# A change to a kernel

A Trainium2 kernel in Tile. Each change is traced through the code before it is run; then its result is given, and at the end why.

## The inputs

From the reference program:

~~~python
D_MODEL = 1024
BATCH = 1
SEQ = 1024
DEPTH = 2
DEC_BATCH = 8
DEC_SEQ = 4
PAST_LEN = 2048
PAGE_SIZE = 128
N_A_LAYERS = DEPTH // 2
N_B_LAYERS = DEPTH - N_A_LAYERS
POOL_WINDOWS = (2, 4, 8, 16)
N_POOL_GROUPS = len(POOL_WINDOWS)
POOL_CH = D_MODEL // N_POOL_GROUPS
POOL_BUF = max(POOL_WINDOWS) - 1
HEAD_DIM = 64
ATTN_WINDOWS = (128, 512, 2048)
ATTN_DILATIONS = (1, 4, 16)
N_ATTN_GROUPS = len(ATTN_WINDOWS)
KV_PER_GROUP = 2
Q_PER_KV = 3
HEADS_PER_GROUP = KV_PER_GROUP * Q_PER_KV
N_Q_HEADS = N_ATTN_GROUPS * HEADS_PER_GROUP
N_KV_HEADS = N_ATTN_GROUPS * KV_PER_GROUP
Q_WIDTH = N_Q_HEADS * HEAD_DIM
KV_WIDTH = N_KV_HEADS * HEAD_DIM
KV_WINDOW = max(ATTN_WINDOWS)
Q_BLOCK = 128
ROPE_THETA = 10000.0
D_FF = 4 * D_MODEL
EPS = 1e-6
kernel_name = "yoco_pool_dilated_swa_decoder_step"
_drawn_inputs = setup_inputs
def setup_inputs(seed: int = 0) -> dict:
    key = jax.random.key(seed)
    ks = jax.random.split(key, 14)
    f32 = jnp.float32
    kv_buf = min(KV_WINDOW, PAST_LEN)
    nrm = lambda k, s: jax.random.normal(k, s, f32)
    return {
        "x_prompt": nrm(ks[0], (BATCH, SEQ, D_MODEL)),
        "x_sample": nrm(ks[1], (DEC_BATCH, DEC_SEQ, D_MODEL)),
        "cache_pool": nrm(ks[2], (N_A_LAYERS, DEC_BATCH, POOL_BUF, D_MODEL)),
        "cache_k": nrm(ks[3], (DEC_BATCH, kv_buf, N_KV_HEADS, HEAD_DIM)),
        "cache_v": nrm(ks[4], (DEC_BATCH, kv_buf, N_KV_HEADS, HEAD_DIM)),
        "norm_gains": 1.0 + 0.05 * nrm(ks[5], (DEPTH, 4, D_MODEL)),
        "kv_norm_gain": 1.0 + 0.05 * nrm(ks[6], (D_MODEL,)),
        "w_pool": nrm(ks[7], (N_A_LAYERS, N_POOL_GROUPS, POOL_CH, POOL_CH)) * POOL_CH ** -0.5,
        "pool_scale": 1.0 + 0.1 * nrm(ks[8], (N_A_LAYERS, D_MODEL)),
        "w_q": nrm(ks[9], (N_B_LAYERS, D_MODEL, Q_WIDTH)) * D_MODEL ** -0.5,
        "w_o": nrm(ks[10], (N_B_LAYERS, Q_WIDTH, D_MODEL)) * Q_WIDTH ** -0.5,
        "w_kv": nrm(ks[11], (D_MODEL, 2 * KV_WIDTH)) * D_MODEL ** -0.5,
        "w_up": nrm(ks[12], (DEPTH, D_MODEL, D_FF)) * D_MODEL ** -0.5,
        "w_down": nrm(ks[13], (DEPTH, D_FF, D_MODEL)) * D_FF ** -0.5,
    }
def setup_inputs(seed=0):
    import zlib
    import numpy as np
    out = dict(_drawn_inputs(seed))
    spreads = {}
    factors = {}
    for name, (base, spread) in spreads.items():
        noise = np.random.default_rng([zlib.crc32(name.encode()), seed]).standard_normal(out[name].shape)
        drawn = base * np.exp(spread * noise) if base else spread * noise
        out[name] = __import__('jax').numpy.asarray(drawn.astype(out[name].dtype))
    for name, factor in factors.items():
        out[name] = (out[name] * factor).astype(out[name].dtype)
    return out
~~~

## The kernel

This version passes the check below. Parts that the changes do not touch are left out, as marked.

~~~python
from contextlib import ExitStack
import numpy as np
import concourse.bass as bass
import concourse.tile as tile
from concourse import mybir
F32 = mybir.dt.float32
F32R = mybir.dt.float32r
AF = mybir.ActivationFunctionType
OP = mybir.AluOpType
AX = mybir.AxisListType
PSUM = bass.MemoryType.PSUM
NA, NB, TT = 544, 512, 1056
HN = (NA, NB)
PC = ((0, 0, 272), (0, 272, 272), (1, 0, 512))
EPS = 1e-6
NEG = -1e30
SCL = 0.125
POOLW = (2, 4, 8, 16)
FG = (1, 4, 16)
C_CORR, C_DM, C_DMN, C_SMP, C_SMN, C_M1, C_M2, C_SM0, C_SEL, C_ID, C_BM, C_END = (
    0, 128, 136, 138, 142, 270, 526, 782, 910, 1294, 1422, 1806)
def wf(ap):
    return ap.bitcast(F32)
class Kern:
    def __init__(self, ctx, tc, h):
        self.ctx, self.tc, self.nc, self.h = ctx, tc, tc.nc, h
        nc = self.nc
        self.xp = ctx.enter_context(tc.tile_pool(name="xp", bufs=1))
        self.cp = ctx.enter_context(tc.tile_pool(name="cp", bufs=1))
        self.rawp = ctx.enter_context(tc.tile_pool(name="rawp", bufs=2))
        self.wp = ctx.enter_context(tc.tile_pool(name="wp", bufs=3))
        self.wq, self.wn, self.gpool, self.ahead, self.wmod = None, 0, True, 300, 4
        self.rp = ctx.enter_context(tc.tile_pool(name="rp", bufs=3))
        self.paux = ctx.enter_context(tc.tile_pool(name="paux", bufs=1, space=PSUM))
        self.pmm = ctx.enter_context(tc.tile_pool(name="pmm", bufs=3, space=PSUM))
        self.naux = self.aux
        self.xres = [tc.dram_tile([128, 8, n], F32, name=f"xres{i}") for i, n in enumerate(HN)]
        nc.scalar.preload_act_table_set("natural_log_exp_and_others")
    def pool(self, st, name, **k):
        return st.enter_context(self.tc.tile_pool(name=name, reuse_waits="tile", **k))
    def mm(self, i=1):
        return (self.pmm if i else self.pma).tile([128, 512], F32, name="mm")
    def aux(self):
        return self.paux.tile([128, 512], F32, name="aux")
    def t(self, dt=F32):
        return self.tp.tile([128, NA], dt, name="t", bufs=3)
    def acc(self):
        return self.tp.tile([128, NA], F32, name="acc", bufs=2)
    def rt(self):
        return self.rp.tile([128, NA], F32, name="r")
    def first(self):
        return self.tc.high_priority()
    def mm3(self, ps, w, c, a, b, first, last):
        nc = self.nc
        c = slice(c * 128, c * 128 + 128)
        nc.tensor.matmul(out=ps, lhsT=w[0][:, c], rhs=a, start=first, stop=False)
        nc.tensor.matmul(out=ps, lhsT=w[0][:, c], rhs=b, start=False, stop=False)
        nc.tensor.matmul(out=ps, lhsT=w[1][:, c], rhs=a, start=False, stop=last)
    def split(self, hi, lo, src, eng=None):
        nc = self.nc
        nc.scalar.activation(out=hi, in_=src, func=AF.Copy)
        (eng or nc.vector).tensor_tensor(out=lo, in0=src, in1=wf(hi), op=OP.subtract)
    def load_w(self, src, gain=None):
        nc = self.nc
        self.wn += 1
        pool = self.wq if self.wq is not None and self.wn % self.wmod == 0 else self.wp
        with self.tc.high_priority(offset=self.ahead):
            r = self.rawp.tile([128, 1024], F32, name="raw")
            nc.sync.dma_start(out=r, in_=src)
            wh = pool.tile([128, 1024], F32R, name="wh")
            wl = pool.tile([128, 1024], F32R, name="wl")
            if gain and not self.gpool:
                for k in range(8):
                    c = slice(k * 128, k * 128 + 128)
                    nc.scalar.activation(out=r[:, c], in_=r[:, c], func=AF.Copy, scale=self.gcol(gain[0][1], k))
                gain = None
            for (c0, c1), g in gain or []:
                v = r.rearrange("p (k c) -> p k c", k=8)[:, :, c0:c1]
                nc.gpsimd.tensor_tensor(
                    out=v, in0=v, in1=self.gn[:, g * 8:g * 8 + 8].unsqueeze(2).to_broadcast([128, 8, c1 - c0]), op=OP.mult)
            self.split(wh, wl, r)
        return wh, wl
    def gcol(self, j, k):
        return self.gn[:, j * 8 + k:j * 8 + k + 1]
    def consts(self):
        nc, h = self.nc, self.h
        self.gn = self.cp.tile([128, 96], F32, name="gn")
        nc.scalar.dma_start(out=self.gn, in_=h["gains"])
        o = self.cp.tile([128, 128], F32, name="ones32")
        nc.vector.memset(o, 1.0)
        self.ones32 = o
        self.ones = self.cp.tile([128, 128], F32R, name="ones")
        nc.vector.tensor_copy(out=self.ones, in_=o)
        self.psg = self.cp.tile([128, 8], F32, name="psg")
        nc.vector.tensor_tensor(out=self.psg, in0=self.gn[:, 72:80], in1=self.gn[:, 8:16], op=OP.mult)
    def rstd(self, out, acc, i, rs2=None, rs4=None):
        with self.first():
            self.rstd_(out, acc, i, rs2, rs4)
    def rstd_(self, out, acc, i, rs2, rs4):
        nc = self.nc
        n = HN[i]
        if not isinstance(acc, list):
            hi, lo = self.t(F32R), self.t(F32R)
            self.split(hi[:, :n], lo[:, :n], acc)
        d = self.t()[:, :n]
        for j, (o, w) in enumerate(self.pieces(i)):
            if isinstance(acc, list):
                ps = acc[j]
            else:
                ps = self.naux()[:, :w]
                nc.tensor.matmul(out=ps, lhsT=self.ones, rhs=hi[:, o:o + w], start=True, stop=False)
                nc.tensor.matmul(out=ps, lhsT=self.ones, rhs=lo[:, o:o + w], start=False, stop=True)
            if rs4 is None:
                nc.vector.tensor_scalar(d[:, o:o + w], ps, 1.0 / 1024, EPS, op0=OP.mult, op1=OP.add)
            else:
                nc.vector.scalar_tensor_tensor(out=d[:, o:o + w], in0=ps, scalar=1.0 / 1024, in1=rs4[:, o:o + w],
                                               op0=OP.mult, op1=OP.mult)
        if rs4 is not None:
            nc.vector.tensor_scalar(d, d, EPS, None, op0=OP.add)
        r, t = self.t()[:, :n], self.t()[:, :n]
        nc.scalar.activation(out=r, in_=d, func=AF.Ln)
        nc.scalar.activation(out=r, in_=r, func=AF.Exp, scale=-0.5)
        nc.scalar.activation(out=t, in_=r, func=AF.Square)
        if rs2 is not None:
            nc.vector.tensor_tensor(out=r, in0=r, in1=rs2, op=OP.mult)
        nc.vector.scalar_tensor_tensor(out=t, in0=t, scalar=-0.5, in1=d, op0=OP.mult, op1=OP.mult)
        nc.vector.scalar_tensor_tensor(out=out[:, :n], in0=t, scalar=1.5, in1=r, op0=OP.add, op1=OP.mult)
    def sumsq(self, acc, src, n, k, scale=1.0, eng=None):
        nc = self.nc
        if k == 0:
            nc.scalar.activation(out=acc, in_=src, func=AF.Square, scale=scale)
        else:
            s = self.t()[:, :n]
            nc.scalar.activation(out=s, in_=src, func=AF.Square, scale=scale)
            (eng or nc.gpsimd).tensor_tensor(out=acc, in0=acc, in1=s, op=OP.add)
    def pesum(self, src, i, pool, scale=None):
        nc = self.nc
        ps = [pool.tile([128, 512], F32, name="sum")[:, :w] for _, w in self.pieces(i)]
        for k in range(8):
            s = self.t()[:, :HN[i]]
            nc.scalar.activation(out=s, in_=src(k), func=AF.Square, scale=1.0 if scale is None else scale(k))
            for j, (o, w) in enumerate(self.pieces(i)):
                nc.tensor.matmul(out=ps[j], lhsT=self.ones32, rhs=s[:, o:o + w], start=k == 0, stop=k == 7)
        return ps
    def pieces(self, i):
        return ((0, 272), (272, 272)) if i == 0 else ((0, 512),)
    def layer0(self, st):
        nc, h, tc = self.nc, self.h, self.tc
        X = self.X = [None, None]
        XL = self.XL = [None, None]
        pa = self.pool(st, "l0a", bufs=1)
        pb = self.pool(st, "l0b", bufs=1, side="right")
        pq = self.pool(st, "l0q", bufs=2, space=PSUM, side="right")
        self.tp = self.pool(st, "l0t", bufs=3, side="right")
        x0 = [pa.tile([128, 8, NA], F32, name="x0a"), None]
        mix = [pa.tile([128, 8, NA], F32, name="mixa"), None]
        x0[1] = pb.tile([128, 8, NB], F32, name="x0b")
        def load_x(i):
            for k in range(0, 8, 2):
                nc.sync.dma_start(out=x0[i][:, k:k + 2, :], in_=h[f"x{i}"][:, k:k + 2, :])
        load_x(0)
        self.consts()
        cc = pb.tile([128, 128], F32, name="cc")
        nc.scalar.dma_start(out=cc, in_=h["cst"][:, :128])
        smp = self.xp.tile([128, 4256], F32, name="xl0")
        ext, *se = (smp[:, o:o + 152 * k].rearrange("p (k b t) -> p k b t", k=k, b=8)
                    for o, k in ((0, 8), (1216, 8), (2432, 6), (3344, 4), (3952, 2)))
        new = ext[:, :, :, 15:19]
        nc.sync.dma_start(out=smp[:, :1216], in_=h["cpool"].rearrange("p k b t -> p (k b t)"))
        self.ahead = -60
        wu = [self.load_w(h["wpool"][u]) for u in range(2)]
        self.ahead = 300
        load_x(1)
        U = [self.xp.tile([128, 8, 528], F32, name=f"xh{i}") for i in (0, 1)]
        mix[1] = self.xp.tile([128, 8, NB], F32, name="xl1")
        nc.gpsimd.memset(U[0][:, :, 0:16], 0.0)
        rsu = [None, None]
        def norm(i):
            rsu[i] = self.cp.tile([128, NA], F32, name=f"rs{i}")[:, :HN[i]]
            self.rstd(rsu[i], self.pesum(lambda k: x0[i][:, k, :], i, pq), i)
        def mixer(i):
            n = HN[i]
            rs = rsu[i]
            if i == 1:
                nc.gpsimd.tensor_copy(out=U[1][:, :, 0:16], in_=U[0][:, :, 512:528])
            def unorm(g):
                for k in (2 * g, 2 * g + 1):
                    nc.vector.scalar_tensor_tensor(out=U[i][:, k, 16:528], in0=x0[i][:, k, :512],
                                                   scalar=self.gcol(0, k), in1=rs[:, :512], op0=OP.mult, op1=OP.mult)
            def window(g):
                w = POOLW[g]
                eng = nc.gpsimd if g == 3 else nc.vector
                ks = slice(2 * g, 2 * g + 2)
                cur, d, lo = U[i][:, ks, :], 1, 0
                while d < w:
                    s = pb.tile([128, 2, 528], F32, name="s" if g < 3 else "s3", bufs=2)
                    lo += d
                    eng.tensor_tensor(out=s[:, :, lo:528], in0=cur[:, :, lo:528], in1=cur[:, :, lo - d:528 - d], op=OP.add)
                    cur, d = s, 2 * d
                if i == 0:
                    cv = cc[:, g * 32:g * 32 + 32].rearrange("p (k t) -> p k t", k=2)
                    eng.tensor_tensor(out=cur[:, :, 16:32], in0=cur[:, :, 16:32], in1=cv, op=OP.mult)
                return cur
            def samples():
                b8 = lambda a: a.rearrange("p (b t) -> p b t", b=8)
                for k in range(8):
                    nc.vector.scalar_tensor_tensor(out=new[:, k], in0=b8(x0[0][:, k, 512:]), scalar=self.gcol(0, k),
                                                   in1=b8(rs[:, 512:NA]), op0=OP.mult, op1=OP.mult)
                cur, d, lo, pd = ext, 1, 0, []
                for g in range(4):
                    s = se[g]
                    lo += d
                    nc.gpsimd.tensor_tensor(out=s[:, :, :, lo:19], in0=cur[:, :, :, lo:19], in1=cur[:, :, :, lo - d:19 - d], op=OP.add)
                    cur, d = s[:, 2:], 2 * d
                    pd.append(s[:, 0:2])
                return pd
            def sdiff(g, e):
                pd = pb.tile([128, 2, 32], F32, name="pds")
                for k in range(2):
                    nc.vector.scalar_tensor_tensor(
                        out=pd[:, k, :].rearrange("p (b t) -> p b t", b=8), in0=e[:, k, :, 15:19], scalar=1.0 / POOLW[g],
                        in1=new[:, 2 * g + k], op0=OP.mult, op1=OP.subtract)
                return pd
            def product(g, cur):
                w = POOLW[g]
                ph = pb.tile([128, 2, NA], F32R, name="ph", bufs=2)
                pl = pb.tile([128, 2, NA], F32R, name="pl", bufs=2)
                pd = cur[:, :, 16:528]
                nc.vector.scalar_tensor_tensor(out=pd, in0=pd, scalar=1.0 / w, in1=U[i][:, 2 * g:2 * g + 2, 16:528],
                                               op0=OP.mult, op1=OP.subtract)
                self.split(ph[:, :, :512], pl[:, :, :512], pd, eng=nc.gpsimd if i == 1 and g > 1 else None)
                if i == 0:
                    self.split(ph[:, :, 512:], pl[:, :, 512:], sdiff(g, sd[g]))
                for mo in range(2):
                    m = 2 * g + mo
                    for o, wd in self.pieces(i):
                        ps = self.mm(i)[:, :wd]
                        for ki in range(2):
                            self.mm3(ps, wu[g // 2], (g % 2) * 4 + ki * 2 + mo, ph[:, ki, o:o + wd], pl[:, ki, o:o + wd],
                                     ki == 0, ki == 1)
                        nc.scalar.activation(out=mix[i][:, m, o:o + wd], in_=ps, func=AF.Copy)
            sd = samples() if i == 0 else None
            unorm(3)
            c3 = window(3)
            for g in range(3):
                unorm(g)
                product(g, window(g))
            product(3, c3)
            if i == 0:
                for k in range(8):
                    nc.sync.dma_start(out=h["pool_s"][:, k], in_=ext[:, k, :, 4:19])
            else:
                nc.sync.dma_start(out=h["pool_p"], in_=U[1][:, :, 513:528])
        def update(i):
            n = HN[i]
            F = self.acc()
            self.rstd(F, self.pesum(lambda m: mix[i][:, m, :], i, pq, scale=lambda m: self.gcol(9, m)), i)
            X[i] = self.xp.tile([128, 8, HN[i]], F32R, name=f"xh{i}")
            XL[i] = self.xp.tile([128, 8, HN[i]], F32R, name=f"xl{i}")
            for m in range(8):
                t = mix[i][:, m, :]
                nc.vector.scalar_tensor_tensor(out=t, in0=t, scalar=self.psg[:, m:m + 1], in1=F[:, :n], op0=OP.mult, op1=OP.mult)
                nc.vector.tensor_tensor(out=x0[i][:, m, :], in0=x0[i][:, m, :], in1=t, op=OP.add)
                nc.scalar.activation(out=X[i][:, m, :], in_=x0[i][:, m, :], func=AF.Copy)
                if i == 0:
                    self.lo_part(i, m, x0)
            if i == 1:
                for m in range(8):
                    self.lo_part(i, m, x0)
        norm(0)
        mixer(0)
        update(0)
        norm(1)
        mixer(1)
        update(1)
        for i in (0, 1):
            self.rs[i] = self.cp.tile([128, NA], F32, name=f"rs{i}")[:, :HN[i]]
            for m in range(8):
                self.sumsq(self.rs[i], x0[i][:, m, :], HN[i], m)
    def lo_part(self, i, m, x0):
        nc = self.nc
        (nc.gpsimd if m % 2 else nc.vector).tensor_tensor(out=self.XL[i][:, m, :], in0=x0[i][:, m, :],
                                                          in1=wf(self.X[i][:, m, :]), op=OP.subtract)
    def mlp(self, l, st, ls, le, pools=None):
        nc, h, tc = self.nc, self.h, self.tc
        X, XL = self.X, self.XL
        ha, ya, wq, xt = pools or self.mlp_pools(l, st)
        yb = self.pool(st, f"yb{l}", bufs=1, side="right")
        self.tp = self.pool(st, f"t{l}", bufs=3, side="right")
        hb = self.pool(st, f"hb{l}", bufs=4, side="right")
        hp, yp = (ha, hb), (ya, yb)
        y, rs2 = [None, None], [None, None]
        wm = h["wmlp"][l]
        H = {}
        def up(w, hh, pc):
            i, o, n = pc
            ps = self.mm(i)[:, :n]
            for k in range(8):
                self.mm3(ps, w, k, X[i][:, k, o:o + n], XL[i][:, k, o:o + n], k == 0, k == 7)
            with self.first():
                r = self.rt()[:, :n]
                nc.scalar.activation(out=r, in_=ps, func=AF.Relu)
                nc.scalar.activation(out=r, in_=r, func=AF.Square)
                self.split(hh[0][:, o:o + n], hh[1][:, o:o + n], r)
        def down(w, c, m, pc):
            i, o, n = pc
            ps = self.mm(i)[:, :n]
            for k in range(4):
                hh = H[c, k, i]
                self.mm3(ps, w, m % 2 * 4 + k, hh[0][:, o:o + n], hh[1][:, o:o + n], k == 0, k == 3)
            ys = y[i][:, m, o:o + n]
            with self.first():
                if c == 0:
                    nc.vector.tensor_copy(out=ys, in_=ps)
                else:
                    nc.vector.tensor_tensor(out=ys, in0=ps, in1=ys, op=OP.add)
        def half(i):
            return [pc for pc in PC if pc[0] == i]
        def ups(c, halves):
            for f in range(4):
                w = self.load_w(wm[c, f], [((0, 128), 4 * l + 2)])
                for i in halves:
                    H[c, f, i] = [hp[i].tile([128, HN[i]], F32R, name=f"h{j}{i}") for j in range(2)]
                    for pc in half(i):
                        up(w, H[c, f, i], pc)
        def downs(c, halves, after=None):
            for i in halves:
                if y[i] is None:
                    y[i] = yp[i].tile([128, 8, HN[i]], F32, name=f"y{i}")
            for m in range(8):
                w = self.load_w(wm[c, 4 + m // 2]) if m % 2 == 0 else w
                for pc in PC:
                    if pc[0] in halves:
                        down(w, c, m, pc)
                if after:
                    after(m)
        for i in (0, 1):
            for c in range(ls):
                self.gpool = l > 0 or i + c > 0
                ups(c, (i,))
                downs(c, (i,))
        self.wq, self.gpool, self.wmod = wq, True, 4
        for i in (0, 1):
            if l == 0:
                self.rstd(self.rs[i], self.rs[i], i)
            rs2[i] = yp[i].tile([128, HN[i]], F32, name=f"rs2{i}")
            nc.gpsimd.tensor_tensor(out=rs2[i], in0=self.rs[i], in1=self.rs[i], op=OP.mult)
            nc.gpsimd.tensor_tensor(out=self.rs[i], in0=rs2[i], in1=rs2[i], op=OP.mult)
        for c in range(ls, 8 - le):
            ups(c, (0, 1))
            downs(c, (0, 1))
        self.wq, self.gpool = None, False
        self.naux = lambda: self.mm(0)
        for i in (0, 1):
            n = HN[i]
            for c in range(8 - le, 8):
                ups(c, (i,))
                if c < 7:
                    downs(c, (i,))
            xs = []
            for m in range(8):
                xs.append(ha.tile([128, 512], F32, name=f"h{m % 2}0") if i else xt.tile([128, NA], F32, name="xt"))
                nc.gpsimd.tensor_tensor(out=xs[m], in0=wf(XL[i][:, m, :]), in1=wf(X[i][:, m, :]), op=OP.add)
            acc = self.acc()[:, :n]
            def after(m):
                with self.first():
                    self.sumsq(acc, y[i][:, m, :], n, m, eng=nc.vector)
            downs(7, (i,), after)
            F = self.acc()
            self.rstd(F, acc, i, rs2=rs2[i], rs4=self.rs[i])
            self.residual(i, [y[i][:, m, :] for m in range(8)], F[:, :n], 4 * l + 3,
                          xs, l, y[i])
            if l == 0:
                self.xnorm(i, [y[i][:, m, :] for m in range(8)])
        self.naux = self.aux
    def mlp_pools(self, l, st):
        return [self.pool(st, f"{n}{l}", bufs=b) for n, b in (("ha", 5), ("ya", 1), ("wq", 1), ("xt", 2))]
    def residual(self, i, y, F, g, x, where, whole=None):
        nc, h = self.nc, self.h
        X, XL = self.X[i], self.XL[i]
        for m in range(8):
            t = y[m]
            nc.vector.scalar_tensor_tensor(out=t, in0=t, scalar=self.gcol(g, m), in1=F, op0=OP.mult, op1=OP.mult)
            nc.vector.tensor_tensor(out=t, in0=t, in1=x[m], op=OP.add)
            if where == 1:
                nc.sync.dma_start(out=h[f"y{i}"][:, m, :], in_=t)
            else:
                self.split(X[:, m, :], XL[:, m, :], t, eng=nc.gpsimd if m < 7 else None)
        if where == 0:
            nc.gpsimd.dma_start(out=self.xres[i], in_=whole)
    def xnorm(self, i, y):
        n = HN[i]
        acc = self.acc()[:, :n]
        for m in range(8):
            self.sumsq(acc, y[m], n, m, eng=self.nc.vector)
        self.rs[i] = self.cp.tile([128, NA], F32, name=f"rs{i}")[:, :n]
        self.rstd(self.rs[i], acc, i)
    def attention(self, sm):
        nc, h, tc = self.nc, self.h, self.tc
        X, XL = self.X, self.XL
        s0, s1, sp, sj = ExitStack(), ExitStack(), ExitStack(), ExitStack()
        pq = self.pool(s1, "atq", bufs=2)
        self.pk = self.pool(s1, "atk", bufs=3)
        self.idn = self.pk.tile([128, 128], F32, name="idn", bufs=1)
        nc.sync.dma_start(out=self.idn, in_=h["cst"][:, C_ID:C_ID + 128])
        cst = self.pk.tile([128, 512], F32, name="acst", bufs=1)
        nc.sync.dma_start(out=cst[:, :512], in_=h["cst"][:, C_M1:C_M1 + 512])
        self.mask = (cst[:, 0:256], cst[:, 256:512])
        pa = self.pool(sp, "atp", bufs=1)
        self.ap = self.pool(s1, "at0", bufs=1, side="right")
        pb = self.pb = self.pool(s1, "at1", bufs=1, side="right")
        p2 = self.p2 = self.pool(sj, "at2", bufs=1, side="right")
        p2.tile([128, 64], F32, name="pad")
# ... lines 414 to 416 left out
        C, S = [None, None], [None, None]
        for i in (0, 1):
            c0 = (0, NA)[i]
            with tc.high_priority(offset=0 if i else 2000):
                for T, nm in ((C, "cos"), (S, "sin")):
                    T[i] = (pa if i else pc0).tile([128, HN[i]], F32, name=f"{nm}{i}")
# ... lines 423 to 426 left out
        def proj_v(g, i):
            F = FG[g]
# ... lines 429 to 443 left out
            V = self.V[g, i] = self.pk.tile([128, 4, 2, 128], F32R, name="V")
# ... lines 445 to 450 left out
            if i == 0:
                ps = self.mm()
                nc.tensor.transpose(ps[:32, :128], vs[:, 512:NA], self.idn)
                self.VN[g] = p2.tile([32, 128], F32, name="VN", bufs=2)
                nc.scalar.activation(out=self.VN[g], in_=ps[:32, :128], func=AF.Copy)
        def proj(g, kv, i):
            F = FG[g]
            if kv == 0:
                if (g, i) not in self.V:
                    proj_v(g, i)
                if i == 0:
                    self.QF[g] = p2.tile([128, 2, 4, 2, 3, 4], F32, name="QF", bufs=2)
                    nc.gpsimd.memset(self.QF[g], 0.0)
                    self.KN[g] = p2.tile([128, 32], F32, name="KN", bufs=2)
# ... lines 465 to 467 left out
            if i == 0:
                self.K[g, kv] = self.pk.tile([128, 2, 1024], F32R, name="K")
            K = self.K[g, kv]
            ar = pa.tile([128, NA], F32, name="ar")
            br = pa.tile([128, NA], F32, name="br")
# ... lines 473 to 499 left out
            for z, r in (("a", ar), ("b", br)):
                hi = pa.tile([128, 512], F32R, name=z + "h")
# ... lines 502 to 505 left out
            QS = self.QS[g, kv, i] = pq.tile([128, 3, 512], F32R, name="QS")
            for z in range(2):
                for y in range(2):
                    src = ab[z][y]
                    p = y * 64 + z * 32
                    for r in range(3):
                        nc.sync.dma_start(out=wf(QS[p:p + 32, r, :]), in_=wf(src[r * 32:r * 32 + 32, :]))
                    kd = K[:, y, i * 512:i * 512 + 512] if g == 0 else \
                        K[:, y, :].rearrange("p (b h i) -> p b h i", b=4, h=2)[:, :, i, :]
                    ks = src[96:128, :] if g == 0 else src[96:128, :].rearrange("p (b i) -> p b i", b=4)
                    for rep in range(2):
                        p = rep * 64 + z * 32
                        nc.sync.dma_start(out=wf(kd[p:p + 32]), in_=wf(ks))
            if i == 0:
                for z, rr in ((0, ar), (1, br)):
                    p = kv * 64 + z * 32
                    for r in range(3):
                        nc.scalar.activation(out=self.QF[g][p:p + 32, :, :, kv, r, :],
                                             in_=rr[r * 32:r * 32 + 32, 512:].rearrange("p (a b i) -> p a b i", a=2, b=4),
                                             func=AF.Copy)
                    nc.scalar.activation(out=self.KN[g][p:p + 32, :], in_=rr[96:128, 512:], func=AF.Copy)
        self.gpool = True
        sets = [(g, kv) for g in range(3) for kv in range(2)]
        for j, (g, kv) in enumerate(sets):
            proj(g, kv, 0)
            self.att(g, kv, 0)
# ... lines 532 to 538 left out
        sj.close()
        pc = self.pool(sj, "at3", bufs=1, side="right")
        self.ONH = {}
        proj(2, 0, 1)
        proj(2, 1, 1)
        sp.close()
        with tc.high_priority(offset=tc.cur_priority - now):
# ... lines 546 to 560 left out
    def att(self, g, kv, i):
        nc, h, pb = self.nc, self.h, self.pb
        F = FG[g]
        if kv == 0:
            self.ST[g, i] = self.ap.tile([128, 4, 2, 6], F32, name=f"ST{g}{i}")
        st = self.ST[g, i]
        QS, KA, KB = self.QS[g, kv, i], self.K[g, kv][:, 0, :], self.K[g, kv][:, 1, :]
        mask = self.mask[1 if g == 2 else 0]
        for b in range(4):
# ... lines 570 to 582 left out
            S = self.pS.tile([128, 2, 2, 256], F32, name="S")
            P = pb.tile([128, 3, 256], F32, name="P", bufs=2)
# ... lines 585 to 593 left out
            nm = pb.tile([128, 3], F32, name="nm", bufs=3)
# ... lines 595 to 598 left out
            PT = self.pS.tile([128, 2, 512], F32, name="PT")
# ... lines 600 to 603 left out
            hi = pb.tile([128, 2, 384], F32R, name="PTh")
            lo = pb.tile([128, 2, 384], F32R, name="PTl")
# ... lines 606 to 612 left out
            og = pb.tile([128, 384], F32, name="og", bufs=2)
# ... lines 614 to 617 left out
    def sample_consts(self):
        nc, h, pb, cp = self.nc, self.h, self.p2, self.ap
        c2 = pb.tile([128, 270], F32, name="c2")
        nc.sync.dma_start(out=c2[:, :142], in_=h["cst"][:, C_DM:C_DM + 142])
        nc.sync.dma_start(out=c2[:, 142:270], in_=h["cst"][:, C_SM0:C_SM0 + 128])
        self.scon = (c2[:96, 0:8], c2[:96, 8:10], c2[:96, 10:14],
                     c2[:96, 14:142].rearrange("p (m b n) -> p m b n", m=2, b=2), c2[:96, 142:270])
        self.ms = cp.tile([128, 2, 3], F32, name="ms")
        self.ls = cp.tile([128, 2, 3], F32, name="ls")
        self.QZ = pb.tile([128, 4, 96], F32, name="QZ")
        nc.gpsimd.memset(self.QZ, 0.0)
        self.OS = {}
    def samples(self, g):
        nc, h, pb, p2 = self.nc, self.h, self.pb, self.p2
        DM, DMN, SMP, SMN, SM0 = self.scon
        ms, ls, OS, QZ = self.ms, self.ls, self.OS, self.QZ
        if 1:
# ... lines 635 to 637 left out
            for bg in range(2):
                for b in range(4):
                    nc.gpsimd.tensor_copy(out=QZ[:, b, b * 24:b * 24 + 24], in_=qf[:, bg, b * 24:b * 24 + 24])
                S = self.pS.tile([128, 2, 2, 256], F32, name="S").rearrange("p a b c -> p a (b c)")
                for b in range(4):
                    kt = p2.tile([128, 512], F32, name="kv", bufs=2)
# ... lines 644 to 646 left out
                P = pb.tile([128, 768], F32, name="P", bufs=2)[:96]
                mx = p2.tile([128, 2], F32, name="mx", bufs=2)[:96]
# ... lines 649 to 660 left out
                nm = p2.tile([128, 1], F32, name="nms", bufs=2)[:96]
# ... lines 662 to 664 left out
                PT = self.pS.tile([128, 2, 512], F32, name="PT")
# ... lines 666 to 668 left out
                pt = pb.tile([128, 2, 384], F32, name="PTh")
# ... lines 670 to 672 left out
                for f in range(nph):
                    vt = p2.tile([128, 512], F32, name="kv", bufs=2)
# ... lines 675 to 678 left out
                ex = pb.tile([128, 768], F32, name="P", bufs=2)[:96, :640].rearrange("p (c d) -> p c d", c=10)
# ... lines 680 to 683 left out
                os = OS[g, bg] = p2.tile([128, 64], F32, name=f"os{g}{bg}")
# ... lines 685 to 687 left out
        self.ONS = self.ap.tile([128, 9, 32], F32, name="ons")
        for bg in range(2):
            M = p2.tile([128, 4], F32, name="M", bufs=2)[:96]
# ... lines 691 to 708 left out
    def joint(self, i, pc):
        nc, h = self.nc, self.h
        if i == 0:
            self.sel = pc.tile([128, 384], F32R, name="sel")
# ... lines 713 to 716 left out
        hx, lx = (self.xp.tile([128, 8, n], F32R, name=f"x{z}{i}") for z in "hl")
        if i == 0:
            self.ONH[0, 8] = [self.cp.tile([128, NA], F32R, name=f"rs{j}") for j in range(2)]
            self.ONH[1, 8] = [self.wp.tile([128, 1024], F32R, name=f"w{z}")[:, :512] for z in "hl"]
# ... lines 721 to 725 left out
        def jn():
            turn[0] ^= 1
            t = self.pS.tile([128, 2, 512], F32, name="PT") if turn[0] else \
                self.pS.tile([128, 2, 2, 256], F32, name="S").rearrange("p a b c -> p a (b c)")
            return t[:, 0, :], t[:, 1, :]
        m, l = [], []
        for g in range(3):
            F = FG[g]
            l.append(pc.tile([128, 512], F32, name=f"jl{g}")[:6])
            m.append(pc.tile([128, 512], F32, name=f"jm{g}")[:6])
# ... lines 736 to 740 left out
        M = pc.tile([128, 512], F32, name="jM")[:6]
# ... lines 742 to 751 left out
        for g in range(3):
            F = FG[g]
# ... lines 754 to 756 left out
            al = pc.tile([128, 512], F32R, name=f"jl{g}")
# ... lines 758 to 761 left out
            for r in range(3):
# ... lines 763 to 765 left out
                O = self.rt()
# ... lines 767 to 777 left out
    def wo(self, i, py):
        nc, h = self.nc, self.h
        n = HN[i]
        acc = self.acc()[:, :n]
        w, ys = {}, []
        for m in range(8):
# ... lines 784 to 786 left out
            y = py[m > 4 if i == 0 else m < 3].tile([128, NA], F32, name="yt")[:, :n]
            pcs = self.pieces(i)
            pss = [None, None]
            for step in range(9 + 3 * (len(pcs) - 1)):
                for j, (o, wd) in enumerate(pcs):
                    k = step - 3 * j
                    if 0 <= k < 9:
                        tt = m * 9 + k
                        if k == 0:
                            pss[j] = self.mm()[:, :wd]
                        hi, lo = self.ONH[i, k]
                        self.mm3(pss[j], w[tt // 8], tt % 8, hi[:, o:o + wd], lo[:, o:o + wd], k == 0, k == 8)
                        if k == 8:
                            with self.first():
                                nc.scalar.activation(out=y[:, o:o + wd], in_=pss[j], func=AF.Copy)
            self.sumsq(acc, y, n, m)
            ys.append(y)
        F = self.acc()
        self.rstd(F, acc, i)
        self.X[i] = self.xp.tile([128, 8, n], F32R, name=f"xh{i}")
        self.XL[i] = self.xp.tile([128, 8, n], F32R, name=f"xl{i}")
        xs = []
        for m in range(8):
            xs.append(self.rt()[:, :n])
            nc.sync.dma_start(out=xs[m], in_=self.xres[i][:, m, :])
        self.residual(i, ys, F[:, :n], 5, xs, 2)
        self.xnorm(i, ys)
def consts_np():
    c = np.zeros((128, C_END), np.float32)
    for g, w in enumerate(POOLW):
        t = np.arange(16)
        c[:, g * 32:g * 32 + 32] = np.tile(w / np.minimum(w, t + 1), 2)[None]
    q = np.arange(96)
    b4, kv, i4 = q // 24, q // 12 % 2, q % 4
    blk = np.arange(8)
    c[:96, C_DM:C_DM + 8] = (blk[None] // 2 == b4[:, None]) & (blk[None] % 2 == kv[:, None])
    c[:96, C_DMN:C_DMN + 2] = np.arange(2)[None] == kv[:, None]
    c[:96, C_SMP:C_SMP + 4] = np.where(np.arange(4)[None] == i4[:, None], 0, NEG)
    n = np.arange(32)
    for m in range(2):
        for bg in range(2):
            same = n[None] // 4 == bg * 4 + b4[:, None]
            ok = n[None] % 4 <= i4[:, None] if m == 0 else n[None] % 4 == i4[:, None]
            o = C_SMN + (m * 2 + bg) * 32
            c[:96, o:o + 32] = np.where(same & ok, 0, NEG)
    i, j = np.arange(128)[:, None], np.arange(128)[None]
    c[:, C_M1:C_M1 + 128] = np.where(j >= i, 0, NEG)
    c[:, C_M1 + 128:C_M1 + 256] = np.where(j <= i, 0, NEG)
    c[:, C_M2:C_M2 + 128] = np.where(j // 32 == i // 32, 0, NEG)
    c[:, C_M2 + 128:C_M2 + 256] = np.where((j // 32 == i // 32) & (j <= i), 0, NEG)
    c[:96, C_SM0:C_SM0 + 128] = np.where(j >= i4[:, None], 0, NEG)
    p = np.arange(128)
    for r in range(3):
        for hd in range(6):
            for base in (0, 32):
                c[base + hd, C_SEL + r * 128:C_SEL + r * 128 + 128] = hd == p // 64 * 3 + r
    c[:, C_ID:C_ID + 128] = np.eye(128)
    c[:, C_BM:C_BM + 384] = (np.arange(96)[None] // 24 == np.arange(4)[:, None]).reshape(1, 384)
    return c
def rope_np():
    inv = (10000.0 ** (-np.arange(0, 64, 2) / 64)).astype(np.float32)
    pos = np.concatenate([np.arange(512), np.tile(2048 + np.arange(4), 8), np.arange(512, 1024)]).astype(np.float32)
    ang = (inv[:, None] * pos[None, :]).astype(np.float32).astype(np.float64)
    f = lambda a: np.tile(a.astype(np.float32), (4, 1))
    return f(np.cos(ang)), f(np.sin(ang))
# ... lines 852 to 854 left out
    xs, xp = I["x_sample"].reshape(32, 1024), I["x_prompt"][0]
# ... lines 856 to 865 left out
    wq, wkv = I["w_q"][0], I["w_kv"]
    tiles = []
# ... lines 868 to 882 left out
        for g, base, st in ((1, 1536, 4), (2, 0, 16)):
# ... lines 884 to 895 left out
OUTS = {"y0": (128, 8, NA), "y1": (128, 8, NB), "pool_p": (128, 8, 15), "pool_s": (128, 8, 8, 15),
# ... lines 897 to 916 left out
        k.rs = [None, None]
# ... lines 918 to 930 left out
def _dump(self):
    nc = self.nc
    for i in (0, 1):
        for nm, t in (("dh", self.X[i]), ("dl", self.XL[i])):
            nc.sync.dma_start(out=self.h[f"{nm}{i}"], in_=wf(t))
Kern.dump = _dump
def kernel(**inputs):
    import concourse.bacc as bacc
    from concourse.bass_utils import run_bass_kernel_spmd
    arrays = lay_out({k: np.asarray(v) for k, v in inputs.items()})
    nc = bacc.Bacc("TRN2", target_bir_lowering=False, num_devices=1)
    h = {n: nc.dram_tensor("in_" + n, a.shape, F32, kind="ExternalInput").ap() for n, a in arrays.items()}
    for n, s in OUTS.items():
        h[n] = nc.dram_tensor("out_" + n, s, F32, kind="ExternalOutput").ap()
    with tile.TileContext(nc) as tc:
        build(nc, tc, h)
    r = run_bass_kernel_spmd(nc, [{"in_" + n: a for n, a in arrays.items()}], core_ids=[0])
    return gather({n: r.results[0]["out_" + n] for n in OUTS})
~~~

## The check

Each version is built for the chip and then run in the instruction-level simulator with its race detector on. The run must end, and the outputs must be finite and agree with the reference within bounds. A version can fail by a data race, a semaphore race, a deadlock, NaN or inf, wrong values, a read of memory that it has not written, or a refusal by the build. The simulator fills memory that was never written with NaN and refuses most reads of bytes that still belong to an earlier tile. Tile gives a tile its slot at its first write; tiles of one tag take their slots in the order in which the code first writes them, while other ready work may be reordered; a deadlock over slots is found when the kernel is built.

## Change 1, to the kernel above

~~~diff
--- before.py
+++ after.py
@@ -29,12 +29,12 @@
         self.cp = ctx.enter_context(tc.tile_pool(name="cp", bufs=1))
         self.rawp = ctx.enter_context(tc.tile_pool(name="rawp", bufs=2))
         self.wp = ctx.enter_context(tc.tile_pool(name="wp", bufs=3))
-        self.wq, self.wn, self.gpool, self.ahead, self.wmod = None, 0, True, 300, 4
+        self.wq, self.wn, self.wlo, self.ahead, self.wmod = None, 0, 0, 300, 4
         self.rp = ctx.enter_context(tc.tile_pool(name="rp", bufs=3))
         self.paux = ctx.enter_context(tc.tile_pool(name="paux", bufs=1, space=PSUM))
         self.pmm = ctx.enter_context(tc.tile_pool(name="pmm", bufs=3, space=PSUM))
         self.naux = self.aux
-        self.xres = [tc.dram_tile([128, 8, n], F32, name=f"xres{i}") for i, n in enumerate(HN)]
+        self.xres = [[tc.dram_tile([128, 8, n], F32, name=f"xres{j}{i}") for i, n in enumerate(HN)] for j in range(3)]
         nc.scalar.preload_act_table_set("natural_log_exp_and_others")
     def pool(self, st, name, **k):
         return st.enter_context(self.tc.tile_pool(name=name, reuse_waits="tile", **k))
@@ -45,7 +45,7 @@
     def t(self, dt=F32):
         return self.tp.tile([128, NA], dt, name="t", bufs=3)
     def acc(self):
-        return self.tp.tile([128, NA], F32, name="acc", bufs=2)
+        return self.tp.tile([128, NA], F32, name="acc", bufs=self.nacc)
     def rt(self):
         return self.rp.tile([128, NA], F32, name="r")
     def first(self):
@@ -69,16 +69,11 @@
             nc.sync.dma_start(out=r, in_=src)
             wh = pool.tile([128, 1024], F32R, name="wh")
             wl = pool.tile([128, 1024], F32R, name="wl")
-            if gain and not self.gpool:
-                for k in range(8):
-                    c = slice(k * 128, k * 128 + 128)
-                    nc.scalar.activation(out=r[:, c], in_=r[:, c], func=AF.Copy, scale=self.gcol(gain[0][1], k))
-                gain = None
             for (c0, c1), g in gain or []:
                 v = r.rearrange("p (k c) -> p k c", k=8)[:, :, c0:c1]
                 nc.gpsimd.tensor_tensor(
                     out=v, in0=v, in1=self.gn[:, g * 8:g * 8 + 8].unsqueeze(2).to_broadcast([128, 8, c1 - c0]), op=OP.mult)
-            self.split(wh, wl, r)
+            self.split(wh, wl, r, eng=nc.gpsimd if self.wlo and self.wn % self.wlo == 0 else None)
         return wh, wl
     def gcol(self, j, k):
         return self.gn[:, j * 8 + k:j * 8 + k + 1]
@@ -133,15 +128,19 @@
             s = self.t()[:, :n]
             nc.scalar.activation(out=s, in_=src, func=AF.Square, scale=scale)
             (eng or nc.gpsimd).tensor_tensor(out=acc, in0=acc, in1=s, op=OP.add)
-    def pesum(self, src, i, pool, scale=None):
+    def pesum(self, src, i, pool):
         nc = self.nc
-        ps = [pool.tile([128, 512], F32, name="sum")[:, :w] for _, w in self.pieces(i)]
+        ps = self.sums(i, pool)
         for k in range(8):
             s = self.t()[:, :HN[i]]
-            nc.scalar.activation(out=s, in_=src(k), func=AF.Square, scale=1.0 if scale is None else scale(k))
-            for j, (o, w) in enumerate(self.pieces(i)):
-                nc.tensor.matmul(out=ps[j], lhsT=self.ones32, rhs=s[:, o:o + w], start=k == 0, stop=k == 7)
+            nc.scalar.activation(out=s, in_=src(k), func=AF.Square)
+            self.pe_add(ps, s, i, k == 0, k == 7)
         return ps
+    def sums(self, i, pool):
+        return [pool.tile([128, 512], F32, name="sum")[:, :w] for _, w in self.pieces(i)]
+    def pe_add(self, ps, s, i, first, last):
+        for j, (o, w) in enumerate(self.pieces(i)):
+            self.nc.tensor.matmul(out=ps[j], lhsT=self.ones32, rhs=s[:, o:o + w], start=first, stop=last)
     def pieces(self, i):
         return ((0, 272), (272, 272)) if i == 0 else ((0, 512),)
     def layer0(self, st):
@@ -151,9 +150,9 @@
         pa = self.pool(st, "l0a", bufs=1)
         pb = self.pool(st, "l0b", bufs=1, side="right")
         pq = self.pool(st, "l0q", bufs=2, space=PSUM, side="right")
-        self.tp = self.pool(st, "l0t", bufs=3, side="right")
+        self.tp, self.nacc = self.pool(st, "l0t", bufs=3, side="right"), 2
+        mix = [pa.tile([128, 8, NA], F32, name="mixa"), None]
         x0 = [pa.tile([128, 8, NA], F32, name="x0a"), None]
-        mix = [pa.tile([128, 8, NA], F32, name="mixa"), None]
         x0[1] = pb.tile([128, 8, NB], F32, name="x0b")
         def load_x(i):
             for k in range(0, 8, 2):
@@ -174,7 +173,7 @@
         U = [self.xp.tile([128, 8, 528], F32, name=f"xh{i}") for i in (0, 1)]
         mix[1] = self.xp.tile([128, 8, NB], F32, name="xl1")
         nc.gpsimd.memset(U[0][:, :, 0:16], 0.0)
-        rsu = [None, None]
+        rsu, ms = [None, None], [None, None]
         def norm(i):
             rsu[i] = self.cp.tile([128, NA], F32, name=f"rs{i}")[:, :HN[i]]
             self.rstd(rsu[i], self.pesum(lambda k: x0[i][:, k, :], i, pq), i)
@@ -233,18 +232,28 @@
                     self.split(ph[:, :, 512:], pl[:, :, 512:], sdiff(g, sd[g]))
                 for mo in range(2):
                     m = 2 * g + mo
+                    if ms[i] is None:
+                        ms[i] = self.acc() if i else self.sums(i, pq)
+                    sq = ms[i] if i and g + mo == 0 else self.t()
                     for o, wd in self.pieces(i):
                         ps = self.mm(i)[:, :wd]
                         for ki in range(2):
                             self.mm3(ps, wu[g // 2], (g % 2) * 4 + ki * 2 + mo, ph[:, ki, o:o + wd], pl[:, ki, o:o + wd],
                                      ki == 0, ki == 1)
-                        nc.scalar.activation(out=mix[i][:, m, o:o + wd], in_=ps, func=AF.Copy)
+                        nc.scalar.activation(out=sq[:, o:o + wd], in_=ps, func=AF.Square, scale=self.gcol(9, m))
+                        nc.scalar.activation(out=mix[i][:, m, o:o + wd], in_=ps, func=AF.Copy, scale=self.psg[:, m:m + 1])
+                    if i == 0:
+                        self.pe_add(ms[i], sq, i, g + mo == 0, g + mo == 4)
+                    elif g + mo:
+                        nc.gpsimd.tensor_tensor(out=ms[i][:, :n], in0=ms[i][:, :n], in1=sq[:, :n], op=OP.add)
             sd = samples() if i == 0 else None
             unorm(3)
             c3 = window(3)
             for g in range(3):
                 unorm(g)
                 product(g, window(g))
+                if i == 0 and g == 0:
+                    norm(1)
             product(3, c3)
             if i == 0:
                 for k in range(8):
@@ -254,39 +263,38 @@
         def update(i):
             n = HN[i]
             F = self.acc()
-            self.rstd(F, self.pesum(lambda m: mix[i][:, m, :], i, pq, scale=lambda m: self.gcol(9, m)), i)
+            self.rstd(F, ms[i][:, :n] if i else ms[i], i)
             X[i] = self.xp.tile([128, 8, HN[i]], F32R, name=f"xh{i}")
             XL[i] = self.xp.tile([128, 8, HN[i]], F32R, name=f"xl{i}")
             for m in range(8):
                 t = mix[i][:, m, :]
-                nc.vector.scalar_tensor_tensor(out=t, in0=t, scalar=self.psg[:, m:m + 1], in1=F[:, :n], op0=OP.mult, op1=OP.mult)
-                nc.vector.tensor_tensor(out=x0[i][:, m, :], in0=x0[i][:, m, :], in1=t, op=OP.add)
-                nc.scalar.activation(out=X[i][:, m, :], in_=x0[i][:, m, :], func=AF.Copy)
-                if i == 0:
-                    self.lo_part(i, m, x0)
-            if i == 1:
-                for m in range(8):
-                    self.lo_part(i, m, x0)
+                nc.vector.tensor_tensor(out=t, in0=t, in1=F[:, :n], op=OP.mult)
+                (nc.gpsimd if m % 2 else nc.vector).tensor_tensor(out=x0[i][:, m, :], in0=x0[i][:, m, :], in1=t, op=OP.add)
+                self.hi_lo(i, m, x0[i][:, m, :], 2)
+                if m % 2:
+                    nc.sync.dma_start(out=self.xres[0][i][:, m - 1:m + 1, :], in_=x0[i][:, m - 1:m + 1, :])
+        def sums(i):
+            self.rs[i] = self.cp.tile([128, NA], F32, name=f"rs{i}")[:, :HN[i]]
+            for m in range(8):
+                self.sumsq(self.rs[i], x0[i][:, m, :], HN[i], m)
         norm(0)
         mixer(0)
         update(0)
-        norm(1)
+        sums(0)
         mixer(1)
         update(1)
-        for i in (0, 1):
-            self.rs[i] = self.cp.tile([128, NA], F32, name=f"rs{i}")[:, :HN[i]]
-            for m in range(8):
-                self.sumsq(self.rs[i], x0[i][:, m, :], HN[i], m)
-    def lo_part(self, i, m, x0):
-        nc = self.nc
-        (nc.gpsimd if m % 2 else nc.vector).tensor_tensor(out=self.XL[i][:, m, :], in0=x0[i][:, m, :],
-                                                          in1=wf(self.X[i][:, m, :]), op=OP.subtract)
+        sums(1)
+    def hi_lo(self, i, m, x, g):
+        nc, g = self.nc, self.gcol(g, m)
+        hi = self.X[i][:, m, :]
+        nc.scalar.activation(out=hi, in_=x, func=AF.Copy, scale=g)
+        nc.vector.scalar_tensor_tensor(out=self.XL[i][:, m, :], in0=x, scalar=g, in1=wf(hi), op0=OP.mult, op1=OP.subtract)
     def mlp(self, l, st, ls, le, pools=None):
         nc, h, tc = self.nc, self.h, self.tc
         X, XL = self.X, self.XL
         ha, ya, wq, xt = pools or self.mlp_pools(l, st)
         yb = self.pool(st, f"yb{l}", bufs=1, side="right")
-        self.tp = self.pool(st, f"t{l}", bufs=3, side="right")
+        self.tp, self.nacc = self.pool(st, f"t{l}", bufs=3, side="right"), 2
         hb = self.pool(st, f"hb{l}", bufs=4, side="right")
         hp, yp = (ha, hb), (ya, yb)
         y, rs2 = [None, None], [None, None]
@@ -318,7 +326,7 @@
             return [pc for pc in PC if pc[0] == i]
         def ups(c, halves):
             for f in range(4):
-                w = self.load_w(wm[c, f], [((0, 128), 4 * l + 2)])
+                w = self.load_w(wm[c, f])
                 for i in halves:
                     H[c, f, i] = [hp[i].tile([128, HN[i]], F32R, name=f"h{j}{i}") for j in range(2)]
                     for pc in half(i):
@@ -334,22 +342,24 @@
                         down(w, c, m, pc)
                 if after:
                     after(m)
+        self.wlo = 2
         for i in (0, 1):
             for c in range(ls):
-                self.gpool = l > 0 or i + c > 0
                 ups(c, (i,))
                 downs(c, (i,))
-        self.wq, self.gpool, self.wmod = wq, True, 4
-        for i in (0, 1):
-            if l == 0:
-                self.rstd(self.rs[i], self.rs[i], i)
-            rs2[i] = yp[i].tile([128, HN[i]], F32, name=f"rs2{i}")
-            nc.gpsimd.tensor_tensor(out=rs2[i], in0=self.rs[i], in1=self.rs[i], op=OP.mult)
-            nc.gpsimd.tensor_tensor(out=self.rs[i], in0=rs2[i], in1=rs2[i], op=OP.mult)
+        self.wq, self.wlo, self.wmod = wq, 0, 4
         for c in range(ls, 8 - le):
             ups(c, (0, 1))
             downs(c, (0, 1))
-        self.wq, self.gpool = None, False
+            if c > ls:
+                continue
+            for i in (0, 1):
+                if l == 0:
+                    self.rstd_(self.rs[i], self.rs[i], i, None, None)
+                rs2[i] = yb.tile([128, HN[i]], F32, name=f"rs2{i}")
+                nc.gpsimd.tensor_tensor(out=rs2[i], in0=self.rs[i], in1=self.rs[i], op=OP.mult)
+                nc.gpsimd.tensor_tensor(out=self.rs[i], in0=rs2[i], in1=rs2[i], op=OP.mult)
+        self.wq, self.wlo = None, 2
         self.naux = lambda: self.mm(0)
         for i in (0, 1):
             n = HN[i]
@@ -359,8 +369,9 @@
                     downs(c, (i,))
             xs = []
             for m in range(8):
-                xs.append(ha.tile([128, 512], F32, name=f"h{m % 2}0") if i else xt.tile([128, NA], F32, name="xt"))
-                nc.gpsimd.tensor_tensor(out=xs[m], in0=wf(XL[i][:, m, :]), in1=wf(X[i][:, m, :]), op=OP.add)
+                xs.append((ha.tile([128, NA], F32, name=f"h{m % 2}0") if i or m not in (2, 3) else
+                           xt.tile([128, NA], F32, name="xt"))[:, :n])
+                nc.sync.dma_start(out=xs[m], in_=self.xres[2 * l][i][:, m, :])
             acc = self.acc()[:, :n]
             def after(m):
                 with self.first():
@@ -384,10 +395,13 @@
             nc.vector.tensor_tensor(out=t, in0=t, in1=x[m], op=OP.add)
             if where == 1:
                 nc.sync.dma_start(out=h[f"y{i}"][:, m, :], in_=t)
+            elif where == 2:
+                self.hi_lo(i, m, t, 6)
+                nc.sync.dma_start(out=self.xres[2][i][:, m, :], in_=t)
             else:
                 self.split(X[:, m, :], XL[:, m, :], t, eng=nc.gpsimd if m < 7 else None)
         if where == 0:
-            nc.gpsimd.dma_start(out=self.xres[i], in_=whole)
+            nc.gpsimd.dma_start(out=self.xres[1][i], in_=whole)
     def xnorm(self, i, y):
         n = HN[i]
         acc = self.acc()[:, :n]
@@ -524,7 +538,6 @@
                                              in_=rr[r * 32:r * 32 + 32, 512:].rearrange("p (a b i) -> p a b i", a=2, b=4),
                                              func=AF.Copy)
                     nc.scalar.activation(out=self.KN[g][p:p + 32, :], in_=rr[96:128, 512:], func=AF.Copy)
-        self.gpool = True
         sets = [(g, kv) for g in range(3) for kv in range(2)]
         for j, (g, kv) in enumerate(sets):
             proj(g, kv, 0)
@@ -808,7 +821,7 @@
         xs = []
         for m in range(8):
             xs.append(self.rt()[:, :n])
-            nc.sync.dma_start(out=xs[m], in_=self.xres[i][:, m, :])
+            nc.sync.dma_start(out=xs[m], in_=self.xres[1][i][:, m, :])
         self.residual(i, ys, F[:, :n], 5, xs, 2)
         self.xnorm(i, ys)
 def consts_np():
~~~

### Trace

1. The diff, hunk by hunk.
- `__init__`: `gpool` is replaced by `wlo`. `xres` becomes three pairs of DRAM tiles.
- `acc()`: `bufs=self.nacc`.
- `load_w`: the ScalarE gain loop goes, and the low part may run on GpSimd.
- `pesum`: divided into `sums` (PSUM tag "sum") and `pe_add`.
- `layer0` pools: `nacc` is 2, and `mixa` and `x0a` swap order.
- `product`: sums of squares go to `ms[i]`, through `sq` of tag "t". For i=0 `ms` is two PSUM "sum" tiles, for i=1 an `acc` tile. `psg` is applied on evacuation.
- Mixer loop: `norm(1)` runs inside `mixer(0)` after g=0.
- `update`: uses `ms`, adds into `x0`, calls `hi_lo` and stores `xres[0]`. `sums(i)` fills `rs`.
- `mlp`: gains dropped from `load_w`, `rstd_` and `rs2` moved after the first joint chunk, `rs2` placed in `yb`, `xs` loaded from `xres[2*l]`.
- `residual`: where=2 calls `hi_lo` and stores `xres[2]`. where=0 stores `xres[1]`, which `wo` reads.

2. `acc()` and `nacc`. `layer0` sets `nacc` to 2 before any `acc()`, and `mlp` sets it again. In layer 0 the order is F of `update(0)`, then `ms[1]`, then F of `update(1)`. F of `update(0)` is last read in `update(0)`, before `ms[1]` is needed, so two slots serve. The attribute persists for `wo`; the part of `attention` that sets `tp` there is left out.

3. Are the `pe_add` flags right? The calls for i=0 have g+mo = 0, 1, 1, 2, 2, 3, 3, 4. `g + mo == 0` is true once, at the first call, and `g + mo == 4` once, at the last. Each piece has its own 2 KiB tile, so its start clears no other group's bits. For i=1, `sq` is `ms[1]` at sum 0 and the seven other calls add into it. The flags close.

4. Where does the "sum" tag stand over time? `pq = self.pool(st, "l0q", bufs=2, space=PSUM, side="right")` gives it two slots, and `pool.tile([128, 512], F32, name="sum")` has no override.
- `norm(0)`: `pieces(0)` has two pieces, so both slots are used. They are released when `rstd_` has read them.
- `product(0, ...)` in `mixer(0)`: `ms[0] = self.sums(0, pq)` takes both slots at the first `pe_add`.
- `ms[0]` gets a matmul for every m from 0 to 7. Its last reads are the `tensor_scalar` instructions in `self.rstd(F, ... ms[i], i)` of `update(0)`.
- After product 0, `norm(1)` calls `pesum(..., 1, pq)`, which asks for one more "sum" tile. That is a third live tile for two slots. It can be written only after `update(0)` reads `ms[0][0]`.

5. Can the rest of `mixer(0)` overtake the blocked `norm(1)`? Unrelated ready work may be reordered, so a blocked "sum" tile need not stop it. The shared tag "t" decides. `t()` is `self.tp.tile([128, NA], dt, name="t", bufs=3)`, and both `pesum` and `sq = ... self.t()` take it from the same `l0t` pool.
- Code order of "t" tiles: sq for m=0 and m=1, then `norm(1)`'s s for k=0 to 7, then three or more tiles of its `rstd_`, then sq for m=2.
- The sq tiles of m=0 and m=1 are released by their `pe_add` matmuls, which can run.
- s for k=0, 1 and 2 can be written by ScalarE, filling all three slots. Each is released only by its matmul into the new "sum" tile, which has no slot.
- s for k=3 has no slot. First writes of one tag follow code order, so sq for m=2 cannot be written either.

6. The cycle in full: sq (m=2) waits for `norm(1)`'s "t" tiles. Those wait for `norm(1)`'s matmuls, which wait for a "sum" slot. The slot waits for `update(0)`'s reads of `ms[0]`, and those wait for the `pe_add` of m=7. That needs sq (m=7), which comes after sq (m=2).

7. Does any priority or data order open it? `self.first()` covers only `rstd`, not `pesum`, and priority frees no slot. The inputs of `norm(1)` come from `load_x(1)`, which is independent and supplies no slot. In the older code `norm(1)` came after `update(0)`, when both "sum" slots were free. The cycle stands for every order.

8. `update` and `hi_lo`. ScalarE Copy with a [128,1] scale, and VectorE `scalar_tensor_tensor` with SBUF inputs, both starting at partition 0, are legal. GpSimd's x0 add touches SBUF only. `psg` is written in `consts()` before `product` reads it. The scaled `mix` times F equals the former product, while `sq` uses the unscaled PSUM value with `gcol(9, m)`, as before.

9. Is the MLP gain applied exactly once? For l=0 `hi_lo` multiplies X by column 2, and for l=1 by column 6, which equals `4 * l + 2`. `rs` is formed from unscaled `x0` or `ys`. X between the layers comes from `split` without gain for the projections. These values agree; the gain arguments inside `proj` are partly left out.

10. `xres`. `xres[0]` is stored by pairs at m=1, 3, 5, 7, covering all eight m, and read at l=0. `xres[2]` is stored in `wo`'s residual and read at l=1. `xres[1]` is stored by `where == 0` and read in `wo`. Each name is written before its read, and Tile tracks the DRAM tiles.

11. `xs` slots in `mlp`, i=0. The `ha` tags h00 and h10 have five slots each, four held by H of chunk 7. xs[0] and xs[1] take the fifths, and xs[4..7] wait for the last `downs`, which does not read `xs`. xs[2] and xs[3] use the two `xt` slots. For i=1 H lies in `hb`, and four tiles per tag fit in five. No cycle there.

12. Moved `rs2`. `rstd_` writes `self.rs` after the first joint chunk, and `rs2` is first read in the final `rstd`, after it. `yb` gains one [128, 544] fp32 tile, 2,176 bytes per partition, and `ya` loses one. Full space totals cannot be formed because `build` is partly left out.

13. Weighing: the riskiest change is `norm(1)` inside `mixer(0)`. It closes a slot cycle between the two-slot "sum" tag and the three-slot "t" tag, certain on every schedule and met in layer 0 when the kernel is built. Nothing else traced fails. The forecast is a deadlock over slots.

Verdict before the run: it deadlocks (chance of passing: 4 in 100).

### Result

The version deadlocked.

~~~text
DeadlockException: Deadlock detected!
Tile wh_863 (needed by I-865, InstActivation from kernel.py::61) is waiting for a slot of tag 'wh' (without tag= or offset=, a tile's tag is its name) of pool 'wp' (bufs=3); all of that tag's slots are held by wh_121, wh_127, wh_795.
Tile sum_267 (needed by I-270, InstMatmult from kernel.py::143) is waiting for a slot of tag 'sum' (without tag= or offset=, a tile's tag is its name) of pool 'l0q' (bufs=2); all of that tag's slots are held by sum_222, sum_223.
Tile t_277 (needed by I-278, InstActivation from kernel.py::136) is waiting for a slot of tag 't' (without tag= or offset=, a tile's tag is its name) of pool 'l0t' (bufs=3); all of that tag's slots are held by t_268, t_271, t_274.
Tile mm_340 (needed by I-341, InstMatmult from kernel.py::56) is waiting for a slot of tag 'mm' (without tag= or offset=, a tile's tag is its name) of pool 'pm0' (bufs=2); all of that tag's slots are held by mm_319, mm_328.
Tile raw_997 (needed by I-998, InstDMACopy from kernel.py::69) is waiting for a slot of tag 'raw' (without tag= or offset=, a tile's tag is its name) of pool 'rawp' (bufs=2); all of that tag's slots are held by raw_861, raw_929.
Tile ph_421 (needed by I-424, InstActivation from kernel.py::61) is waiting for a slot of tag 'ph' (without tag= or offset=, a tile's tag is its name) of pool 'l0b' (bufs=2); all of that tag's slots are held by ph_308, ph_369.
If the tiles on a line above must be live at the same time, raise bufs= for their tag or give some of them another tag.
  line 958, in kernel: with tile.TileContext(nc) as tc:
~~~

## Trying a fix

Steps 4 to 6 found it: sum_267 is the one "sum" tile of `norm(1)`, sum_222 and sum_223 are `ms[0]`, and t_268, t_271, t_274 are s for k=0 to 2, blocking t_277. `norm(1)` needs another bank; the "aux" tile is idle then.

~~~diff
--- before.py
+++ after.py
@@ -131,5 +131,5 @@
     def pesum(self, src, i, pool):
         nc = self.nc
-        ps = self.sums(i, pool)
+        ps = [self.aux()] if i else self.sums(i, pool)
         for k in range(8):
             s = self.t()[:, :HN[i]]
~~~

The single 512-column sum of `norm(1)` now lies in the `paux` bank, whose next printed user is `update(1)`. Its matmuls can run while both "sum" slots hold `ms[0]`, so the "t" tiles are released in code order. No PSUM is added. A fault further on may still show: `XL[1]` shares a slot with `mix[1]` and is now written inside the `update` loop, though ready reads can be reordered past it. SBUF totals rest partly on left-out lines. Chance of passing: 82 in 100.

The patched version passed the check.

The run confirms that `norm(1)` can complete inside `mixer(0)` once its sum lies in the "aux" tile, and that the further fault the forecast feared over `XL[1]` and `mix[1]` did not appear; the patched version was not run on a chip. The patch cures the fault and keeps the whole change. It only ties "aux" to `norm(1)` until its sum is read, before `update(1)` needs it.

## Why change 1 failed

The rule that decides is the check's: first writes of one tag follow code order. A later tile of a tag therefore cannot overtake an earlier one that waits, even when its own inputs are ready. Before the change `norm(1)` stood after `update(0)`, so the reads that free both "sum" slots did not depend on any scratch tile of `norm(1)`.

On a chip. The build stops while the instructions are being ordered, so no program exists and nothing reaches a chip.

The trace in hindsight. The forecast was right, and steps 4 to 6 decided it; the message shows the slot holders they name.

Step 12 is false in "`rs2` is first read in the final `rstd`": the first read is the next GpSimd instruction, `in0=rs2[i], in1=rs2[i]`, which writes `self.rs[i]`.

Step 7 found no order that opens the cycle, and the build agrees, though one build shows the scheduler's own order alone. Steps 2, 9 and 12 met left-out lines and said so. The passing run of the patched version agrees with what steps 8 to 11 say of values and slots, which the failing build could not test.

To carry over. When a reduction is moved between the first and last use of another one, count the live tiles of each tag both use, PSUM and scratch. Then check whether the blocked reduction's scratch tiles precede, in code order, those the slot holder still needs.
